# A change to a kernel

A Trainium2 kernel in Tile. Each change is traced through the code before it is run; then its result is given, and at the end why.

## The inputs

From the reference program:

~~~python
D_MODEL = 1024
BATCH = 1
SEQ = 512
DEPTH = 2
N_MIXERS = 2
N_GDN_LAYERS = (DEPTH + N_MIXERS - 1) // N_MIXERS
N_MLA_LAYERS = DEPTH // N_MIXERS
GDN_HEADS = 8
GDN_HEAD_DIM = 128
GDN_KEY_DIM = GDN_HEADS * GDN_HEAD_DIM
GDN_VALUE_DIM = GDN_HEADS * GDN_HEAD_DIM
GDN_CONV = 4
GDN_CHUNK = 64
GDN_IN = 2 * GDN_KEY_DIM + 2 * GDN_VALUE_DIM + 2 * GDN_HEADS
MLA_HEADS = 8
MLA_NOPE = 128
MLA_ROPE = 64
MLA_V = 128
MLA_Q_RANK = 384
MLA_KV_RANK = 256
MLA_IN = MLA_Q_RANK + MLA_KV_RANK + MLA_ROPE
ROPE_THETA = 10000.0
Q_BLOCK = 128
D_FF = ((8 * D_MODEL + 3 * 256 - 1) // (3 * 256)) * 256
N_MOD = 6
EPS = 1e-6
DEPTH_2 = 1
RET_HEADS = 4
RET_QK_DIM = 128
RET_V_DIM = 256
RET_CHUNK = 128
ATTN_Q_HEADS = 16
ATTN_KV_HEADS = 2
ATTN_HEAD_DIM = 64
WINDOW = 128
ATTN_BLOCK = 128
D_FF_2 = -(-8 * D_MODEL // (3 * 256)) * 256
RET_QK = RET_HEADS * RET_QK_DIM
RET_V = RET_HEADS * RET_V_DIM
ATTN_Q = ATTN_Q_HEADS * ATTN_HEAD_DIM
ATTN_KV = ATTN_KV_HEADS * ATTN_HEAD_DIM
def setup_inputs(seed=0):
    out = dict(first_inputs(seed))
    for name, value in second_inputs(seed + 1).items():
        if name != "x":
            out[name + "_2"] = value
    return out
def setup_inputs(seed=0):
    import zlib
    import numpy as np
    out = dict(_drawn_inputs(seed))
    spreads = {}
    factors = {'gdn_norm_g': 3.941,
     'mla_q_norm_g': 8.0,
     'mla_kv_norm_g': 7.739,
     'ln1_g_2': 3.765,
     'b_in_2': 2.796,
     'ret_norm_g_2': 8.0,
     'attn_sinks_2': 64.0,
     'ln2_g_2': 12.15,
     'lnf_g_2': 7.718}
    for name, (base, spread) in spreads.items():
        noise = np.random.default_rng([zlib.crc32(name.encode()), seed]).standard_normal(out[name].shape)
        drawn = base * np.exp(spread * noise) if base else spread * noise
        out[name] = __import__('jax').numpy.asarray(drawn.astype(out[name].dtype))
    for name, factor in factors.items():
        out[name] = (out[name] * factor).astype(out[name].dtype)
    return out
~~~

## The kernel

This version passes the check below. Parts that the changes do not touch are left out, as marked.

~~~python
import itertools
import math
from contextlib import ExitStack, nullcontext
import numpy as np
import concourse.bacc as bacc
import concourse.bass as bass
import concourse.tile as tile
from concourse import mybir
from concourse.bass_utils import run_bass_kernel_spmd
F32 = mybir.dt.float32
F32R = mybir.dt.float32r
I32 = mybir.dt.int32
# ... lines 13 to 16 left out
P = 128
T = 512
D = 1024
KD = 8
NC4 = 4
DFF = 2816
FGROUPS = ((0, 8), (8, 15), (15, 22))
EPS = 1e-6
NEG = -1e30
H1 = 8
def shape_constants():
    f32 = np.float32
    i = np.arange(P)
    c = {}
# ... lines 31 to 37 stand in the diff
    sq.append(np.where(i[None, :] > i[:, None], 0.0, NEG))
    c["c_sq"] = np.ascontiguousarray(np.stack(sq, 1).astype(f32))
    inv = (10000.0 ** (-np.arange(0, 64, 2) / 64)).astype(f32)
    cols = np.zeros((P, 2), f32)
    cols[:, 0] = inv[i % 32]
    cols[:, 1] = np.where((i // 32) % 2 == 0, -1.0, 1.0)
    c["c_col"] = cols
# ... lines 45 to 74 left out
def laid_out(inputs):
    a = {name: np.asarray(x) for name, x in inputs.items()}
    out = {name: a[name] for name in PLAIN}
    out["xT"] = a["x"][0].T.reshape(KD, P, T).transpose(1, 0, 2)
# ... lines 79 to 86 left out
    uq = a["mla_w_uq"].reshape(1, 384, H1, 192)
# ... lines 88 to 92 left out
class Weight:
    def __init__(self, ap, lo=0, hi=None):
        self.ap, self.lo, self.hi = ap, lo, ap.shape[2] if hi is None else hi
# ... lines 96 to 105 left out
HALF = (slice(0, T // 2), slice(T // 2, T))
def mm3(nc, ps, whi, wlo, hhi, hlo, first, last):
    nc.tensor.matmul(ps, whi, hhi, start=first, stop=False)
    nc.tensor.matmul(ps, whi, hlo, start=False, stop=False)
    nc.tensor.matmul(ps, wlo, hhi, start=False, stop=last)
class Loom:
    def __init__(self):
        self.t = 0.0
    def run(self, chains, filler, side=None, every=4):
        at = {g: self.t for g in chains}
        count, tries = 0, 0
        while at:
            ready = [g for g in at if at[g] <= self.t]
            for g in ready:
# ... lines 120 to 122 left out
                if r is END:
# ... lines 124 to 127 left out
            if ready:
                continue
            c = next(filler, END)
            if c is END or c is None:
# ... lines 132 to 134 left out
            else:
                self.t += c
                count, tries = count + 1, 0
                if side is not None and count % every == 0:
# ... lines 139 to 142 left out
def v4(a):
    return a.rearrange("p (c t) -> p c t", c=NC4)
def b4(a):
    return a.rearrange("p (c o) -> p c o", o=1).broadcast_to([P, NC4, P])
CS = [slice(c * P, (c + 1) * P) for c in range(NC4)]
class Norm:
    late = False
    def __init__(self, net, gain, shift=None, pre=None, fresh=None):
        self.net, self.gain, self.shift, self.pre = net, gain, shift, pre
        self.scales = [1.0] if pre is None else [1.0, pre]
# ... lines 153 to 155 left out
    def add(self, n, half=None):
        net, nc = self.net, self.net.nc
        cols = slice(0, T) if half is None else HALF[half]
        x = net.xT[n][:, cols]
        for i, s in enumerate(self.scales):
            sc = s if isinstance(s, float) else s[:, n:n + 1]
            if n == 0:
                nc.scalar.activation(self.acc[i][:, cols], x, AF.Square, scale=sc)
                continue
            sq = net.nm.tile([P, T], F32, name="sq", bufs=3)[:, cols]
            nc.scalar.activation(sq, x, AF.Square, scale=sc)
            if n == KD - 1:
                self.last[i] = sq
            else:
                (nc.gpsimd if half is None else nc.vector).tensor_tensor(self.acc[i][:, cols], self.acc[i][:, cols], sq, op=ALU.add)
    def sums(self, half):
        net, nc = self.net, self.net.nc
        ps = net.s("ssps")
        for i in range(len(self.scales)):
            for c in range(2):
                cs = CS[2 * half + c]
                o = ps[:, 2 * i + c:2 * i + c + 1]
                nc.tensor.matmul(o, self.acc[i][:, cs], net.ones[:, 0:1], start=True, stop=False)
                nc.tensor.matmul(o, self.last[i][:, CS[c]], net.ones[:, 0:1], start=False, stop=True)
        return ps
    def steps(self, half):
# ... lines 182 to 184 left out
        ps = self.sums(half)
# ... lines 186 to 188 left out
        for k in range(KD):
# ... lines 190 to 194 left out
            x = net.xT[k][:, cols]
            t = net.nm.tile([P, T // 2], F32, name="nt", bufs=4)
# ... lines 197 to 231 left out
    def add(self, n, half=None):
# ... lines 233 to 240 left out
        nc.scalar.activation(hi, x, AF.Copy, scale=g)
# ... lines 242 to 245 left out
        ps = self.sums(half)
# ... lines 247 to 255 left out
class Net:
    def __init__(self, tc, I, es):
        self.tc, self.nc, self.I, self.es = tc, tc.nc, I, es
        self.cst = self.pool("cst", 1, es)
        self.sm = self.pool("sm", 4, es)
        self.adp = self.pool("adp", 1, es)
        self.hp = self.pool("hp", 8, es)
        self.xp = self.pool("xp", KD, es)
        self.pp = self.pool("pp", 3, es, space=PSUM)
        self.sp = self.pool("sp", 5, es, space=PSUM)
        self.wide, self.turn, self.lopool, self.quick, self.behind = False, 0, False, False, None
        es.enter_context(tc.manual_schedule(engines={mybir.EngineType.PE}))
    def pool(self, name, bufs, es, **k):
        if k.get("space") is None:
            k["reuse_waits"] = "tile"
        return es.enter_context(self.tc.tile_pool(name=name, bufs=bufs, **k))
# ... lines 272 to 274 left out
    def first(self, gen, offset=300):
# ... lines 276 to 282 left out
        return self.xp.tile([P, T], F32, name=name, tag="x")
    def ps(self, name="ps"):
# ... lines 285 to 289 left out
    def s(self, name="sps"):
        self.turn += 1
        if self.wide and self.turn % 8 < 3:
            return self.bank(name)
        return self.sp.tile([P, T], F32, name=name, tag="sp")
    def constants(self):
        nc, I, cst = self.nc, self.I, self.cst
        self.ones = cst.tile([P, P + 232], F32, name="ones")[:, 0:P]
        nc.vector.memset(self.ones, 1.0)
        self.sq = cst.tile([P, 3, P], F32, name="c_sq")
        self.ident, self.triu, self.mneg_up = (self.sq[:, i, :] for i in range(3))
        col = cst.tile([P, 2], F32, name="c_col")
        nc.scalar.dma_start(col, I["c_col"])
        self.invf, self.ropesign = col[:, 0:1], col[:, 1:2]
    def W(self, name, layer=0):
        return Weight(self.I[name][layer])
    def start(self, pool, small, ab, specs):
        nc, I, sm = self.nc, self.I, self.sm
        xs, xt = [], []
        for k in range(0, KD, 2):
            xt.append(pool.tile([P, 2, T], F32, name="xt", bufs=4))
            nc.sync.dma_start(xt[-1], I["xT"][:, k:k + 2, :])
            xs.extend(xt[-1][:, i, :] for i in range(2))
        vec = self.cst.tile([P, NCOL], F32, name="columns")
        self.crow = self.cst.tile([P, D], F32, name="crow")
        nc.sync.dma_start(self.sq[:, 0, :], I["c_sq"][:, 0, :])
        nc.sync.dma_start(self.crow, I["c"].broadcast_to([P, D]))
        nc.sync.dma_start(vec, I["columns"])
        self.v, at = {}, 0
        for key, _, n in COLUMNS:
            self.v[key] = vec[:, at:at + n]
            at += n
        self.adab, self.bin = self.v["adab"], self.v["bin"]
        with self.tc.high_priority(offset=1000):
            acc = pool.tile([P, 2, T], F32, name="xacc")
            for k in range(NC4):
                sq = acc if k == 0 else pool.tile([P, 2, T], F32, name="xsq", bufs=3)
                if k < NC4 - 1:
                    nc.scalar.activation(sq, xt[k], AF.Square)
                else:
                    nc.vector.tensor_tensor(sq[:, 0, :], xt[k][:, 0, :], xt[k][:, 0, :], op=ALU.mult)
                    nc.scalar.activation(sq[:, 1, :], xt[k][:, 1, :], AF.Square)
# ... lines 332 to 338 left out
            for c in range(NC4):
                for i, x in enumerate((acc, sq)):
                    nc.tensor.matmul(sums[:, c:c + 1], x[:, 0, CS[c]], self.ones[:, 0:1], start=i == 0, stop=i == 1)
# ... lines 342 to 345 left out
            for c in range(NC4):
                if c % 2:
                    lasta = nc.scalar.activation(dg[:, c, :], self.ident, AF.Copy, scale=rs[:, c:c + 1])
# ... lines 349 to 353 left out
            nc.scalar.copy(row, ps)
        self.mod = self.cst.tile([P, 2, 6, KD], F32, name="mod")
        nc.scalar.activation(self.crow, self.crow, AF.Silu)
        self.dt = self.cst.tile([P, 2, H1], F32, name="dtb")
        nc.scalar.dma_start(self.dt[:, 0, :], I["gdn_dt_bias"].broadcast_to([P, H1]))
        nc.scalar.dma_start(self.dt[:, 1, :], I["gdn_a_log"].broadcast_to([P, H1]))
        self.na = self.cst.tile([P, H1], F32, name="na")
# ... lines 361 to 365 left out
        raw = self.cst.tile([P, 2, KD], F32, name="modraw")
# ... lines 367 to 370 left out
        def load(k):
            ws.append([pool.tile([P, D], F32, name="adaw", bufs=8) for _ in range(2)])
            for v, t in enumerate(ws[-1]):
                nc.sync.dma_start(t, I["ada_w"][0, 8 * v + k])
        def reduce(k):
            for v, t in enumerate(ws[k]):
                nc.vector.tensor_tensor_reduce(t, t, self.crow, 1.0, 0.0, ALU.mult, ALU.add, raw[:, v, k:k + 1])
        def columns(k):
            nc.vector.tensor_tensor(self.mod[:, 0, 0:2, k], raw[:, :, k], self.adab[:, 0:16].rearrange("p (v k) -> p v k", v=2)[:, :, k], op=ALU.add)
# ... lines 380 to 382 left out
        def upper(k):
# ... lines 384 to 386 left out
            nc.scalar.activation(hi, xs[k], AF.Identity, scale=g[:, k:k + 1], bias=self.mod[:, 0, 0, k:k + 1])
            nc.scalar.activation(xs[k], xs[k], AF.Identity, scale=g[:, k:k + 1], bias=self.mod[:, 0, 0, k:k + 1])
# ... lines 389 to 426 left out
        nc.scalar.dma_start(self.sq[:, 1:3, :], I["c_sq"][:, 1:3, :])
        nc.vector.tensor_scalar(self.convh, self.convh, 0.5, None, op0=ALU.mult)
        return h, pss[0], pss[1:]
    def rsqrt(self, x, n, out=None, name="rs"):
        nc, sm = self.nc, self.sm
        y = out if out is not None else sm.tile([P, n], F32, name=name + "y")
# ... lines 433 to 439 left out
    def ada(self, layer, vecs):
        nc = self.nc
        while self.behind is None:
            yield
        for v in vecs:
            raw = self.sm.tile([P, KD], F32, name="adaraw", bufs=2)
            for k in range(KD):
                wt = self.adp.tile([P, D], F32, name="adaw", bufs=2)
                nc.sync.dma_start(wt, self.I["ada_w"][layer, 8 * v + k])
                yield
                with self.tc.issue_after(self.behind):
                    nc.vector.tensor_tensor_reduce(wt, wt, self.crow, 1.0, 0.0, ALU.mult, ALU.add, raw[:, k:k + 1])
            o = (layer * 6 + v) * KD
            nc.vector.tensor_tensor(self.mod[:, layer, v, :], raw, self.adab[:, o:o + KD], op=ALU.add)
# ... lines 454 to 459 stand in the diff
        assert kc * n <= 1024
        raw = self.wr.tile([P, kc, n], F32, name="wraw", tag="wraw", align_bytes=self.align)
        at = 0
        for w in ws:
            nc.sync.dma_start(raw[:, :, at:at + w.shape[2]], w)
            at += w.shape[2]
        if self.align is None:
            hi, lo = (self.wp.tile([P, 1088], F32R, name=x, tag=x)[:, self.off:self.off + kc * n].rearrange("p (k n) -> p k n", k=kc) for x in ("whi", "wlo"))
        else:
            hi, lo = (self.wp.tile([P, kc, n], F32R, name=x, tag=x) for x in ("whi", "wlo"))
# ... lines 470 to 476 stand in the diff
        step = 1024 // n
        a, out = 0, ([], [])
        for m in range(-(-w.kn // step)):
            b = a + -(-(w.kn - a) // (-(-w.kn // step) - m))
            hi, lo = self.panel(w.tiles(a, b, c, n))
            out[0].extend(hi[:, i, :] for i in range(b - a))
            out[1].extend(lo[:, i, :] for i in range(b - a))
            a = b
        return out
    def proj(self, ps, wt, h, cols=slice(0, T), ks=None):
        n = len(wt[0])
        for k in range(n) if ks is None else ks:
# ... lines 489 to 515 left out
    def add_to_x(self, n, ps, gate, cols=slice(0, T)):
        x = self.xT[n][:, cols]
        if gate is None:
# ... lines 519 to 521 left out
    def residual(self, w, h, gate, norm, firsts=(), side=lambda: None, pre=None, nh=4):
        pre, wt, fw = pre or {}, {}, []
        loom, done, ready = Loom(), {}, {}
# ... lines 525 to 527 left out
        def get(n):
# ... lines 529 to 531 left out
            elif KD <= n < KD + len(firsts) and len(fw) == n - KD:
                fw.append(firsts[n - KD]())
            self.lopool, self.off = False, 0
        def products():
# ... lines 536 to 549 left out
            for half, cols in enumerate(HALF):
# ... lines 551 to 558 left out
                done[half] = loom.t + (3 if half else 1.2)
                if norm.late:
                    ready[half] = loom.t + 1.8
# ... lines 562 to 564 left out
            for half, cols in enumerate(HALF):
                while ready.get(half, 1e9) > loom.t:
# ... lines 567 to 571 left out
        def statistics(half):
            while done.get(half, 1e9) > loom.t:
                yield 0, 0.3
            yield from norm.steps(half)
            ready.setdefault(half, loom.t + 1.5)
        f = products()
        loom.run([self.first(statistics(0)), self.first(statistics(1))], f)
        loom.t += 10
# ... lines 580 to 584 left out
        ps = self.s(name)
        return [ps[:, 0:256], ps[:, 256:512]]
    def tr4(self, src):
        ps = self.s("trps")
        for cs in CS:
            self.nc.tensor.transpose(ps[:, cs], src[:, cs], self.ident)
        return ps
    def gdn_gates(self, pool, ps):
        nc, I = self.nc, self.I
        abT = self.g_gh("abT")[0:16, :]
        nc.vector.tensor_copy(abT, ps[0:16, :])
        ps = self.s("abps2")
        for c in range(NC4):
            nc.tensor.transpose(ps[:, 16 * c:16 * c + 16], abT[:, CS[c]], self.ident[:16, :16])
# ... lines 599 to 601 left out
        tl = lambda name: pool.tile([P, NC4, H1], F32, name=name)
        bc = lambda a: a.rearrange("p (o h) -> p o h", o=1).broadcast_to([P, NC4, H1])
# ... lines 604 to 618 left out
        nc.scalar.activation(beta, ab[:, :, 8:16], AF.Exp, scale=-1.0)
# ... lines 620 to 623 left out
        ps = self.s("gcps")
# ... lines 625 to 627 left out
        th = lambda name: pool.tile([P, H1, NC4], F32, name=name)
# ... lines 629 to 637 left out
    def gdn_conv(self, t1, ps, ch):
        nc = self.nc
        y, z = t1("cy"), t1("cz")
        if self.quick:
            ps, raw = t1("craw"), ps
            nc.scalar.copy(ps, raw)
        w = lambda i: self.convh[:, i, ch:ch + 1]
        nc.scalar.activation(y, ps, AF.Copy, scale=w(3))
        if ch >= 16:
            for i in (2, 1, 0):
                nc.vector.scalar_tensor_tensor(y[:, 3 - i:T], ps[:, 0:T - 3 + i], w(i), y[:, 3 - i:T], op0=ALU.mult, op1=ALU.add)
        else:
            nc.scalar.activation(z[:, 1:T], ps[:, 0:T - 1], AF.Copy, scale=w(2))
            nc.gpsimd.memset(z[:, 0:1], 0.0)
            nc.vector.scalar_tensor_tensor(y[:, 2:T], ps[:, 0:T - 2], w(1), y[:, 2:T], op0=ALU.mult, op1=ALU.add)
            nc.vector.scalar_tensor_tensor(z[:, 3:T], ps[:, 0:T - 3], w(0), z[:, 3:T], op0=ALU.mult, op1=ALU.add)
            nc.gpsimd.tensor_tensor(y, y, z, op=ALU.add)
        nc.scalar.activation(z, y, AF.Tanh)
        nc.vector.scalar_tensor_tensor(y, z, 1.0, y, op0=ALU.add, op1=ALU.mult)
        return y
    def gdn_keys(self, h, hl, q, k, lp, st):
# ... lines 659 to 661 left out
        for c in range(NC4):
            nc.tensor.matmul(rps[:, CS[c]], self.g_g[:, c, h:h + 1].broadcast_to([P, P]), self.triu, start=True, stop=True)
        dm = self.g_gh("at")
        nc.vector.tensor_tensor(v4(dm), v4(rps), self.mneg_up.rearrange("p (o t) -> p o t", o=1).broadcast_to([P, NC4, P]), op=ALU.add)
        st.qd = self.g_gh("qd")
        nc.scalar.activation(st.qd, rps, AF.Exp)
        for c, cs in enumerate(CS):
# ... lines 669 to 671 left out
        kps = self.tr4(k)
        ss = sm.tile([P, 2, NC4], F32, name="gss")
        junk = self.g_hd.tile([P, 2, T], mybir.dt.bfloat16, name="junk", tag="junk", bufs=1)
        for c, cs in enumerate(CS):
            nc.scalar.activation(junk[:, 0, cs], kps[:, cs], AF.Square, accum_out=ss[:, 0, c:c + 1])
        st.kraw = self.g_gh("kraw")
        nc.scalar.copy(st.kraw, kps)
        yield 0.43, 0
        qps = self.tr4(q)
        for c, cs in enumerate(CS):
# ... lines 682 to 691 left out
        st.nt, st.at = self.g_gh("nt"), dm
        nc.gpsimd.tensor_tensor(v4(st.nt), v4(dm), b4(b[:, 1, :]), op=ALU.mult)
        yield 0.43, 10
        for out, rhs in ((st.nt, k), (st.at, q)):
            ps = self.s("gps")
            for cs in CS:
                nc.tensor.matmul(ps[:, cs], k[:, cs], rhs[:, cs], start=True, stop=True)
            nc.vector.tensor_tensor(out, ps, out, op=ALU.mult)
            if out is st.nt:
                for b in range(4):
                    bs = slice(32 * b, 32 * b + 32)
                    nc.sync.dma_start(lp[16 * hl + 4 * b:16 * hl + 4 * b + 4].rearrange("c j i -> j c i"), v4(st.nt)[bs, :, bs])
            yield 0.85, 0
    def gdn_invert(self, n, lp, out):
# ... lines 706 to 709 left out
        xp = self.g_pr.tile([n, 1024], F32, name="xp")
# ... lines 711 to 713 left out
        for j in range(31):
# ... lines 715 to 717 left out
            for r, e in cut:
                a = e - r
                t = self.g_pr.tile([n, 160], F32, name="xt_", tag="xt_", bufs=2)[:, 0:a * m].rearrange("p (i m) -> p i m", i=a)
                nc.vector.tensor_tensor(t, l3[:, j, r:e].rearrange("p (i o) -> p i o", o=1).broadcast_to([n, a, m]),
                                        x3[:, j, 0:m].rearrange("p (o m) -> p o m", o=1).broadcast_to([n, a, m]), op=ALU.mult)
# ... lines 723 to 731 left out
    def gdn_fetch(self, hl, st, inv):
        st.x, st.xt = self.x("ix"), self.x("ixt")
        for dst, src in zip((st.x, st.xt), inv):
            self.nc.gpsimd.memset(dst, 0.0)
            for b in range(4):
                bs = slice(32 * b, 32 * b + 32)
                self.nc.sync.dma_start(v4(dst)[bs, :, bs], src[16 * hl + 4 * b:16 * hl + 4 * b + 4].rearrange("c i m -> i c m"))
    def gdn_head(self, h, st, v, sg, sc, scans, done):
        nc, sm = self.nc, self.sm
        t2 = self.g_t2
        eg, gl, egl = self.g_eg[:, h, :], self.g_gl[:, h, :], self.g_egl[:, h, :]
        b, nt, x, xt = st.b, st.nt, st.x, st.xt
        kg, kd, vt = t2("kg"), st.kraw, v
        def scaled(out, ps, col):
            for c, cs in enumerate(CS):
                nc.scalar.activation(out[:, cs], ps[:, cs], AF.Copy, scale=col[:, c:c + 1])
        scaled(kg, st.kraw, eg)
# ... lines 749 to 775 stand in the diff
        for cs in CS[1:]:
            nc.tensor.matmul(wps[:, cs], kg[:, cs], xt[:, cs], start=True, stop=True)
        u, wt = vt, kg
        scaled(u, ups, b[:, 0, :])
        nc.scalar.copy(wt[:, P:T], wps[:, P:T])
        yield 1.5, 1
        while self.scans >= scans():
# ... lines 783 to 786 left out
        for c, cs in enumerate(CS):
# ... lines 788 to 806 left out
        for c, cs in enumerate(CS):
# ... lines 808 to 811 left out
        scaled(ot, ops, rs)
        yield 0, 10
        otp = self.tr4(ot)
        o = self.g_gh("of")
        nc.vector.scalar_tensor_tensor(o, otp, self.g_gh_, sg, op0=ALU.mult, op1=ALU.mult)
# ... lines 817 to 819 left out
    def gdn(self):
        nc, I = self.nc, self.I
        w = self.W("gdn_w_in")
        R = dict(side="right")
        tile_ = lambda pool, tag: lambda name: pool.tile([P, T], F32, name=name, tag=tag)
        with ExitStack() as es, ExitStack() as e2, ExitStack() as e3:
            self.weights(es, 2, **R)
            wg = self.wr, self.wp
            with self.tc.tile_pool(name="start", bufs=1, **R) as sp:
                with self.tc.tile_pool(name="startw", bufs=4, **R) as self.wp, self.tc.tile_pool(name="startab", bufs=1, **R) as small:
                    h, abps, pss = self.start(sp, small, self.W("gdn_w_ab").tiles(0, KD, 0, 16),
                                              [(w, c) for c in (0, 1024, P, 1024 + P, 2 * P, 1024 + 2 * P)[:4]])
            self.wr, self.wp = wg
            gh, g1 = self.pool("gh", 25, es, **R), self.pool("gd1", 1, es, **R)
            self.g_t1 = self.g_t2 = tile_(self.pool("gt", 23, e2, **R), "gt")
# ... lines 835 to 842 stand in the diff
            loom = Loom()
            gates = self.gdn_gates(g1, abps)
            keyed, cut = [0], (0, H1)
# ... lines 846 to 861 stand in the diff
                when = lambda: keyed[0] >= i - 2
                return [(self.w(w, P * i), h, conv(("q", i), self.g_t1, i), when),
                        (self.w(w, 1024 + P * i), h, conv(("k", i), self.g_t1, 8 + i), when)]
            def vg(i):
                when = lambda: len(of) >= i - 6
                return [(self.w(w, 2048 + P * i), h, conv(("v", i), self.g_t2, 16 + i), when),
                        (self.w(w, 3072 + P * i), h, gate(i), when)]
# ... lines 869 to 872 left out
            order = [(qk, i) for i in range(2, H1)] + [(vg, i) for i in range(H1)]
            F = self.stream([t for make, i in order for t in make(i)])
            side = self.ada(0, (2, 3, 4))
            until = lambda *keys: all(ready.get(k, 1e9) <= loom.t for k in keys)
            def keys():
                yield 0, 7
                yield from self.first(gates, 300)
                for i in range(H1):
# ... lines 881 to 886 left out
                    yield from self.gdn_keys(i, i - cut[g], got.pop(("q", i)), got.pop(("k", i)), lps[g], sts[i])
# ... lines 888 to 892 left out
            def invert():
                for g in range(len(cut) - 1):
# ... lines 895 to 897 left out
                    self.quick = True
                    yield 0, 4
                    yield from self.gdn_invert(16 * (cut[g + 1] - cut[g]), lps[g], inv[g])
                    self.quick = False
                    ready["inv", g] = loom.t + 10
            def heads(first):
                def fetch(i):
# ... lines 905 to 909 left out
                    ready["x", i] = loom.t + 6
                while todo:
# ... lines 912 to 914 left out
                    if ("x", i) not in ready:
# ... lines 916 to 920 left out
                    for n, r in enumerate(self.gdn_head(i, sts[i], got.pop(("v", i)), got.pop(("g", i)), scb[0][:, CS[first]], scans, lambda o: split(i, o))):
                        yield r
                        if n == 11 and todo and ("x", todo[0]) not in ready:
                            fetch(todo[0])
            def rest():
                while True:
                    r = next(F, END)
                    if r is END:
# ... lines 929 to 933 left out
            def split(i, o):
                hi, lo = (gh.tile([P, T], F32R, name=x, tag="gh") for x in ("ohi", "olo"))
                self.split(hi, lo, o)
                oh[i], of[i], ready["o", i] = (hi, lo), True, loom.t + 2
            self.xT = [None] * KD
            pre, wo = {}, self.W("gdn_w_out")
            def load_x():
                for k in range(KD):
                    self.xT[k] = self.x("xT")
                    nc.sync.dma_start(self.xT[k], I["xT"][:, k, :])
            def spare(n):
                wt = ([], [])
                for j in range(2):
                    raw = self.g_t2("oraw").rearrange("p (k n) -> p k n", k=4)
                    nc.sync.dma_start(raw, wo.tiles(4 * j, 4 * j + 4, n * P, P)[0])
                    hi, lo = (self.g_t2(x).bitcast(F32R).rearrange("p (k n) -> p k n", k=4) for x in ("owh", "owl"))
                    self.split(hi, lo, raw)
# ... lines 951 to 953 left out
            def tail():
# ... lines 955 to 959 left out
                for k in range(KD):
                    while not until(("o", k)):
                        if len(ns) == 2 and len(of) > 4:
                            ns.append(2)
                            pre[2] = [spare(2), self.ps("ops"), KD]
                            for kk in range(k):
                                product(2, kk)
                                yield Q3
                        elif len(of) > 5 and 3 not in pre:
                            pre[3] = [spare(3), None, 0]
                        elif self.xT[0] is None and len(of) > 2:
                            load_x()
                        else:
                            yield None
                    for n in ns:
                        product(n, k)
                        yield Q3
            fill = rest()
            todo = list(range(H1))
            scb, self.scans, self.wide = [], 0, False
            scans = lambda: 2
            loom.run([self.first(heads(i), 100) for i in range(LANES)] + [self.first(keys(), 600), self.first(invert(), 100)], fill, side, 2)
            loom.t += 100
# ... lines 983 to 988 left out
            if self.xT[0] is None:
# ... lines 990 to 993 left out
    def ffn_weights(self, l):
        names = ("gate", "up", "down")
# ... lines 996 to 999 left out
    def ffn(self, l, before, first, gate, norm, firsts, side=None):
        nc, h = self.nc, before.h
        wg, wu, wd = self.ffn_weights(l)
        with ExitStack() as es:
            fa, fs = self.pool("ffa", 8, es), self.pool("ffs", 2, es)
            sg, a = {}, None
            def gate_done(c):
                def done(ps):
                    sg[c] = fs.tile([P, T], F32, name="fsg")
                    if before.late:
                        nc.vector.tensor_tensor(sg[c], ps, before.row, op=ALU.mult)
                        nc.scalar.activation(sg[c], sg[c], AF.Silu)
                        nc.gpsimd.tensor_tensor(sg[c], sg[c], before.row, op=ALU.mult)
                    else:
                        nc.scalar.activation(sg[c], ps, AF.Silu)
                return done
            def up_done(c, a):
                def done(ps):
                    ar = fs.tile([P, T], F32, name="far")
                    self.behind = nc.vector.tensor_tensor(ar, ps, sg.pop(c), op=ALU.mult).ins
# ... lines 1020 to 1034 left out
            for n, _ in enumerate(self.stream(specs[len(first):])):
                if side is not None and n % 5 == 0:
                    next(side, None)
            if side is not None:
# ... lines 1039 to 1042 left out
    def rope_tables(self, t):
        nc, I = self.nc, self.I
# ... lines 1045 to 1047 left out
        nc.sync.dma_start(pi, I["positions"].broadcast_to([P, T]))
# ... lines 1049 to 1084 left out
    def latent_norm(self, xs, gain, width, out):
# ... lines 1086 to 1091 left out
        ps = self.s("lnps")
        for c, cs in enumerate(CS):
# ... lines 1094 to 1110 left out
    def mla(self, h, first, gate, norm, firsts):
        nc, I, sm = self.nc, self.I, self.sm
        scale = 192.0 ** -0.5
        with ExitStack() as es:
# ... lines 1115 to 1117 left out
            mask = self.pool("mmask", 1, es).tile([P, T], F32, name="mask")
            dgs = self.pool("mdg", 4, es)
            nc.gpsimd.memset(mask[:, 0:384], 0.0)
            nc.scalar.dma_start(mask[:, 384:512], I["c_sq"][:, 3, :])
            loom, ready = Loom(), {}
            until = lambda *keys: all(ready.get(k, 1e9) <= loom.t for k in keys)
            cq, ckv, hkv, hq = [], [t("ckv"), t("ckv")], ([tr("kvh"), tr("kvh")], [tr("kvl"), tr("kvl")]), ([], [])
            for c, ps in zip(ckv, first):
                nc.scalar.copy(c, ps)
            kr = t("kr")
            nc.scalar.copy(kr, first[2])
            self.rotate(t, kr, 32, self.cos, self.sin)
            def latent(ps):
                cq.append(t("cq"))
                nc.scalar.copy(cq[-1], ps)
                if len(cq) == 3:
                    ready["cq"] = loom.t + 1
            def norms():
                yield from self.latent_norm(ckv, self.v["mkv"], 256, hkv)
                ready["hkv"] = loom.t + 2
# ... lines 1138 to 1147 left out
            kn, v, qn, qr, opsum, of, oh, left = {}, {}, {}, {}, {}, {}, {}, [4] * H1
# ... lines 1149 to 1202 left out
            def attend():
                while units:
# ... lines 1205 to 1225 left out
                    for j, tp in zip(two, self.two(qi, "mtp")):
# ... lines 1227 to 1229 left out
                        ((nc.scalar.copy, nc.vector.tensor_copy)[j])(pts[j][:, 0:nk], tp[:, 0:nk])
                    yield 0.214 * (qi + 1), 1.2
                    for j in two:
# ... lines 1233 to 1235 left out
                        for kj in range(qi + 1):
                            vt = v[p, kj // 2][:, 256 * (kj % 2) + P * j:256 * (kj % 2) + P * (j + 1)]
                            nc.tensor.matmul(opsum[hh][:, qs], vt, pts[j][:, CS[kj]], start=kj == 0, stop=kj == qi)
# ... lines 1239 to 1245 left out
            loom.run([self.first(norms(), 300)] + [self.first(attend(), 300) for _ in range(2)], f)
            loom.t += 100
# ... lines 1248 to 1255 left out
    def ret_head(self, hh, t, c, q, k, v, sg, bank, done):
        nc, sm = self.nc, self.sm
        kt = self.tr4(k)
        kd = t("rkd")
        nc.scalar.activation(kd, kt, AF.Copy, scale=c.kdec[:, hh:hh + 1])
        sps = self.s("rsc")
        for cs in CS:
            nc.tensor.matmul(sps[:, cs], k[:, cs], q[:, cs], start=True, stop=True)
        st = t("rst_")
        bc = lambda a: a[:, hh, :].rearrange("p (o t) -> p o t", o=1).broadcast_to([P, NC4, P])
        nc.vector.tensor_tensor(v4(st), v4(sps), bc(c.intra), op=ALU.mult)
        nc.gpsimd.tensor_tensor(v4(q), v4(q), bc(c.qdec), op=ALU.mult)
# ... lines 1268 to 1271 left out
        for i, cs in enumerate(CS):
# ... lines 1273 to 1296 left out
        for i in range(NC4):
            half = slice(256 * (i % 2), 256 * (i % 2) + 256)
            o, y = ops[i // 2][:, half], yn[i // 2][:, half]
            if i % 2:
                nc.scalar.activation(y, o, AF.Identity, scale=rs[:, i:i + 1], bias=var[:, 1, i:i + 1])
# ... lines 1302 to 1304 left out
        for j in range(2):
            tp = self.s("rtp")
            for i, cs in enumerate(CS):
# ... lines 1308 to 1310 left out
            nc.vector.scalar_tensor_tensor(sg[j], tp, c.rgh[:, f:f + 1], sg[j], op0=ALU.mult, op1=ALU.mult)
            done(sg[j])
            yield 0.43, 0
    def swa_tile(self, i, t, c, q, bank, done):
        nc, sm = self.nc, self.sm
        g, rows = i // 4, (slice(0, 64), slice(64, 128))
        sink = c.sink[:, 2 * i:2 * i + 2].rearrange("p (e o) -> p e o", o=1).broadcast_to([P, 2, 2])
        o = bank("so")
        for u in range(2):
            at = [(x, 256 * x + (0 if 2 * u + x else P), 256 * x + 256) for x in range(2)]
            sc = [self.s("ssc"), self.s("ssc")]
            for x, a, z in at:
                b = 2 * u + x
                for e in range(2):
                    nc.tensor.matmul(sc[e][:, a:z], q[rows[e], CS[b]], c.kdup[g][rows[e], (b + 1) * P - (z - a):(b + 1) * P], start=True, stop=True)
# ... lines 1326 to 1328 left out
            for e in range(2):
                for x, a, z in at:
                    nc.vector.tensor_tensor_reduce(ex[e][:, a:z], sc[e][:, a:z], c.mask[:, 256 - (z - a):256], 1.0, NEG, ALU.add, ALU.max, m[:, e, x:x + 1])
            nc.vector.scalar_tensor_tensor(m, m, 0.125, sink, op0=ALU.mult, op1=ALU.max)
            nc.vector.tensor_scalar(nm, m, -1.0, None, op0=ALU.mult)
            for e in range(2):
                for x, a, z in at:
                    nc.scalar.activation(ex[e][:, a:z], ex[e][:, a:z], AF.Exp, bias=nm[:, e, x:x + 1], scale=0.125, accum_out=su[:, e, x:x + 1])
# ... lines 1337 to 1341 left out
            for e in range(2):
                for x, a, z in at:
                    if e:
                        nc.vector.tensor_scalar(ex[e][:, a:z], ex[e][:, a:z], rs[:, e, x:x + 1], None, op0=ALU.mult)
                    else:
                        nc.scalar.activation(ex[e][:, a:z], ex[e][:, a:z], AF.Copy, scale=rs[:, e, x:x + 1])
            yield 0.0017 * sum(2 * (z - a) for _, a, z in at) / 2, 10
            pt = []
            for e in range(2):
# ... lines 1351 to 1356 left out
                (nc.vector.tensor_copy if e else nc.scalar.copy)(pt[e][:, a:T], tp[:, a:T])
            yield 0.107 * (8 if u else 6), 1.5
            for x, a, z in at:
                b = 2 * u + x
                for y in range(a, z, P):
                    kc = b + 1 - (z - y) // P
                    for e in range(2):
                        nc.tensor.matmul(o[rows[e], CS[b]], c.vt[:, kc * P + 64 * g:kc * P + 64 * g + 64], pt[e][:, y:y + P],
# ... lines 1365 to 1367 left out
    def block2(self, before, first, norm, firsts):
        nc, I, sm, h = self.nc, self.I, self.sm, before.h
        w = self.W("w_in_2")
        with ExitStack() as es:
# ... lines 1372 to 1378 left out
            for k in range(KD):
                nc.sync.dma_start(away[:, k, :], self.xT[k])
# ... lines 1381 to 1383 left out
            for i in range(2):
                x = self.adp.tile([P, 2, T], F32, name="tab", tag="adaw", bufs=2)
                nc.scalar.dma_start(x, I["c_rope"][:, 2 * i:2 * i + 2, :])
# ... lines 1387 to 1390 left out
            nc.vector.tensor_scalar(c.rgh, self.v["ret"], 0.5, None, op0=ALU.mult)
            c.kdec = load("kdec", 4, I["c_kdec"])
            c.sink = load("sink", 16, I["attn_sinks_2"].broadcast_to([P, 16]))
            c.intra, c.qdec = (t(x).rearrange("p (h t) -> p h t", h=4) for x in ("intra", "qdec"))
            nc.scalar.dma_start(c.intra, I["c_intra"])
            nc.scalar.dma_start(c.qdec, I["c_qdec"].rearrange("(o h) t -> o h t", o=1).broadcast_to([P, 4, P]))
            brv = [t("brv"), t("brv")]
# ... lines 1398 to 1404 stand in the diff
            oa, ob, raw = ([], []), ([None] * KD, [None] * KD), {}
            mg, th = [None] * KD, {}
            def biased(name, ps, b):
                x = t(name)
                nc.vector.tensor_tensor(x, ps, before.row, op=ALU.mult)
                nc.scalar.activation(x, x, AF.Identity, bias=self.bin[:, b:b + 1])
                return x
            def rot(key, b, half):
                def done(ps):
                    o = 0 if half == 64 else 2
                    got[key], ready[key] = self.rotate(t, biased("rx", ps, b), half, tab[o], tab[o + 1]), loom.t + 15
                return done
            def silu(hh, j):
                def done(ps):
# ... lines 1419 to 1421 left out
                    nc.scalar.activation(s, y, AF.Tanh, scale=0.5)
                    nc.vector.scalar_tensor_tensor(s, s, 1.0, y, op0=ALU.add, op1=ALU.mult)
                    got["g", hh, j], ready["g", hh, j] = s, loom.t + 2
                return done
            def values(hh):
# ... lines 1427 to 1433 left out
                def products(g):
                    def run(ps, wt):
                        for i in range(2):
                            cs = CS[2 * g + i]
# ... lines 1438 to 1442 left out
                def done(g):
                    def run(ps):
                        x = t("rv")
                        for i in range(2):
                            a = slice(256 * i, 256 * (i + 1))
                            nc.vector.scalar_tensor_tensor(x[:, a], ps[:, a], before.col[:, 2 * g + i:2 * g + i + 1],
                                                           brv[hh // 2][:, 256 * (hh % 2):256 * (hh % 2 + 1)], op0=ALU.mult, op1=ALU.add)
                        got["v", hh, g], ready["v", hh, g] = x, loom.t + 1.5
                    return run
                return [(weights, products(g), done(g)) for g in range(2)]
            def gate(key, b):
                def done(ps):
                    th[key] = t("gth")
                    nc.vector.tensor_tensor(th[key], ps, before.row, op=ALU.mult)
                    nc.scalar.activation(th[key], th[key], AF.Tanh, bias=binh[:, b:b + 1], scale=0.5)
                return (self.w(w, b * P), h, done)
            def branch_a(n):
                def done(ps):
                    mg[n] = self.x("mg")
                    nc.vector.scalar_tensor_tensor(mg[n], th.pop(("a", n)), 1.0, ps, op0=ALU.add, op1=ALU.mult)
                    if n == KD - 1:
                        del oa[0][:], oa[1][:]
                        for i in list(raw):
                            halves(i, raw.pop(i))
                return (self.w(self.W("w_ret_out_2"), n * P), oa, done, lambda: len(oa[0]) == KD)
            mh = ([], [])
            def branch_b(n):
                def done(ps):
# ... lines 1471 to 1477 left out
                    self.xT[n] = self.x("xT")
                    nc.sync.dma_start(self.xT[n], away[:, n, :])
                return (self.w(self.W("w_attn_out_2"), n * P), ob, done, lambda: all(ob[0]))
# ... lines 1481 to 1483 left out
            def swa_out(i):
                def done(ps):
                    if oa[0]:
                        raw[i] = t("sof")
                        nc.scalar.copy(raw[i], ps)
# ... lines 1489 to 1502 left out
            def vals(ps):
                x = biased("sv", ps, 33)
                ready["sv"] = loom.t + 1
                got["sv"] = x
# ... lines 1507 to 1530 left out
            def chain(bank):
                while heads:
# ... lines 1533 to 1535 left out
                    yield from self.ret_head(hh, t, c, got.pop(("q", hh)), got.pop(("k", hh)), [got.pop(("v", hh, g)) for g in range(2)],
                                             [got.pop(("g", hh, j)) for j in range(2)], bank, ret_out)
                while tiles:
# ... lines 1539 to 1541 left out
                    if "sv" in got:
                        vps = self.tr4(got.pop("sv"))
                        c.vt = t("svt")
                        nc.vector.tensor_copy(c.vt, vps)
                        yield 0.43, 1
                    yield from self.swa_tile(i, t, c, got.pop(("sq", i)), bank, swa_out(i))
            self.wide = False
            loom.run([self.first(chain(bank), 200) for bank in (self.bank, self.s)], f)
            loom.t += 100
# ... lines 1551 to 1572 left out
            row = net.nm.tile([P, T // 2], F32, name="nt", bufs=4)
# ... lines 1574 to 1617 left out
def kernel(**inputs):
    nc = bacc.Bacc("TRN2", target_bir_lowering=False, num_devices=1)
    arrays, I = {}, {}
    for name, a in {**laid_out(inputs), **shape_constants()}.items():
        arrays[f"in_{name}_dram"] = a
        I[name] = nc.dram_tensor(f"in_{name}_dram", a.shape, mybir.dt.from_np(a.dtype), kind="ExternalInput").ap()
# ... lines 1624 to 1628 left out
~~~

## The check

Each version is built for the chip and then run in the instruction-level simulator with its race detector on. The run must end, and the outputs must be finite and agree with the reference within bounds. A version can fail by a data race, a semaphore race, a deadlock, NaN or inf, wrong values, a read of memory that it has not written, or a refusal by the build. The simulator fills memory that was never written with NaN and refuses most reads of bytes that still belong to an earlier tile. Tile gives a tile its slot at its first write; tiles of one tag take their slots in the order in which the code first writes them, while other ready work may be reordered; a deadlock over slots is found when the kernel is built.

## Change 1, to the kernel above

~~~diff
--- before.py
+++ after.py
@@ -31,7 +31,7 @@
     sq = [np.eye(P), (i[:, None] <= i[None, :]) * 1.0]
     sq.append(np.where(i[:, None] <= i[None, :], 0.0, NEG))
     sq.append(np.where(i[None, :] <= i[:, None], 0.0, NEG))
-    for s in (32, 64):
+    for s in (32,):
         same = (i[:, None] // (2 * s)) == (i[None, :] // (2 * s))
         low = ((i[:, None] // s) % 2 == 1) & ((i[None, :] // s) % 2 == 0)
         sq.append((same & low) * 1.0)
@@ -454,6 +454,8 @@
     def split(self, dst_hi, dst_lo, raw, pool=False):
         self.nc.scalar.copy(dst_hi, raw)
         (self.nc.gpsimd if pool else self.nc.vector).tensor_tensor(dst_lo, raw, dst_hi.bitcast(F32), op=ALU.subtract)
+    def ahead(self):
+        return self.tc.high_priority(offset=1000) if self.quick else nullcontext()
     def panel(self, ws):
         nc = self.nc
         kc, n = ws[0].shape[1], sum(w.shape[2] for w in ws)
@@ -470,7 +472,7 @@
         parts = 2 if kc > 1 else 1
         cut = [kc * i // parts for i in range(parts + 1)]
         for a, b in zip(cut, cut[1:]):
-            with self.tc.high_priority(offset=1000) if self.quick else nullcontext():
+            with self.ahead():
                 self.split(hi[:, a:b, :], lo[:, a:b, :], raw[:, a:b, :], pool=self.lopool)
         return hi, lo
     def cols(self, w, c=0, n=P):
@@ -749,27 +751,35 @@
         last = nc.vector.tensor_tensor(v4(kd), v4(st.kraw), b4(egl), op=ALU.mult)
         if h == 0:
             self.behind = last.ins
-        m4 = lambda i: self.lev[:, i, :].rearrange("p (o t) -> p o t", o=1).broadcast_to([P, NC4, P])
-        for lv in range(2):
-            y = t2("iy")
-            yps = self.s("yps")
-            for cs in CS:
-                nc.tensor.matmul(yps[:, cs], nt[:, cs], x[:, cs], start=True, stop=True)
-            nc.vector.tensor_tensor(v4(y), v4(yps), m4(lv), op=ALU.mult)
-            if lv == 0:
-                vps = self.tr4(v)
-                scaled(vt, vps, b[:, 2, :])
-            yield 1.3, 1.8
-            if lv == 0:
-                p1 = self.s("p1")
-                for cs in CS:
-                    nc.tensor.matmul(p1[:, cs], xt[:, cs], y[:, cs], start=True, stop=True)
-                nc.vector.tensor_tensor(x, p1, x, op=ALU.add)
-            p2 = self.s("p2")
-            for cs in CS:
-                nc.tensor.matmul(p2[:, cs], y[:, cs], xt[:, cs], start=True, stop=True)
-            nc.vector.tensor_tensor(xt, p2, xt, op=ALU.add)
-            yield 1.3, 1.8
+        y = t2("iy")
+        yps = self.s("yps")
+        for cs in CS:
+            nc.tensor.matmul(yps[:, cs], nt[:, cs], x[:, cs], start=True, stop=True)
+        nc.vector.tensor_tensor(v4(y), v4(yps), self.lev.rearrange("p (o t) -> p o t", o=1).broadcast_to([P, NC4, P]), op=ALU.mult)
+        vps = self.tr4(v)
+        scaled(vt, vps, b[:, 2, :])
+        yield 1.3, 1.8
+        p1 = self.s("p1")
+        for cs in CS:
+            nc.tensor.matmul(p1[:, cs], xt[:, cs], y[:, cs], start=True, stop=True)
+        nc.vector.tensor_tensor(x, p1, x, op=ALU.add)
+        p2 = self.s("p2")
+        for cs in CS:
+            nc.tensor.matmul(p2[:, cs], y[:, cs], xt[:, cs], start=True, stop=True)
+        nc.vector.tensor_tensor(xt, p2, xt, op=ALU.add)
+        yield 1.7, 1.8
+        up, low = slice(0, 64), slice(64, P)
+        y2 = t2("iy")
+        yps = self.s("yps")
+        for cs in CS:
+            nc.tensor.matmul(yps[low, cs][:, up], nt[up, cs][:, low], x[up, cs][:, up], start=True, stop=True)
+        nc.vector.tensor_copy(v4(y2)[low, :, up], v4(yps)[low, :, up])
+        yield 0.5, 1.2
+        p2 = self.s("p2")
+        for cs in CS:
+            nc.tensor.matmul(p2[up, cs][:, up], y2[low, cs][:, up], xt[low, cs][:, low], start=True, stop=True)
+        nc.vector.tensor_tensor(v4(xt)[up, :, low], v4(p2)[up, :, up], v4(xt)[up, :, low], op=ALU.add)
+        yield 0.5, 1.2
         ups, wps = self.s("ups"), self.s("wps")
         for cs in CS:
             nc.tensor.matmul(ups[:, cs], xt[:, cs], vt[:, cs], start=True, stop=True)
@@ -835,8 +845,8 @@
             self.g_hd, self.g_pr = self.pool("ghd", 2, e2, **R), self.pool("gpr", 1, e3, **R)
             self.g_dr = gdr = self.pool("gdr", 2, es, space=bass.MemoryType.DRAM)
             self.g_gh = tile_(gh, "gh")
-            self.lev = g1.tile([P, 2 * P + 24], F32, name="lev")[:, 0:2 * P].rearrange("p (l n) -> p l n", l=2)
-            nc.scalar.dma_start(self.lev, I["c_sq"][:, 4:6, :])
+            self.lev = g1.tile([P, 2 * P + 24], F32, name="lev")[:, 0:P]
+            nc.scalar.dma_start(self.lev, I["c_sq"][:, 4, :])
             self.g_gh_ = g1.tile([P, 1], F32, name="gh_")
             nc.vector.tensor_scalar(self.g_gh_, self.v["gdn"], 0.5, None, op0=ALU.mult)
             got, ready, sts, of, lps, inv = {}, {}, {}, {}, {}, {0: [], 1: []}
@@ -846,16 +856,18 @@
             group = lambda i: int(i >= cut[1])
             def conv(key, t, ch):
                 def done(ps):
-                    got[key], ready[key] = self.gdn_conv(t, ps, ch), loom.t + 8
+                    with nullcontext():
+                        got[key], ready[key] = self.gdn_conv(t, ps, ch), loom.t + 8
                 return done
             def gate(i):
                 def done(ps):
                     sg = self.g_t2("sg")
-                    if self.quick:
-                        ps, raw = self.g_t2("graw"), ps
-                        nc.scalar.copy(ps, raw)
-                    nc.scalar.activation(sg, ps, AF.Tanh, scale=0.5)
-                    nc.vector.scalar_tensor_tensor(sg, sg, 1.0, ps, op0=ALU.add, op1=ALU.mult)
+                    with nullcontext():
+                        if self.quick:
+                            ps, raw = self.g_t2("graw"), ps
+                            nc.scalar.copy(ps, raw)
+                        nc.scalar.activation(sg, ps, AF.Tanh, scale=0.5)
+                        nc.vector.scalar_tensor_tensor(sg, sg, 1.0, ps, op0=ALU.add, op1=ALU.mult)
                     got["g", i], ready["g", i] = sg, loom.t + 3
                 return done
             def qk(i):
@@ -1398,7 +1410,7 @@
             for j in range(2):
                 nc.scalar.dma_start(brv[j], I["b_in_2"][:, 1024 + T * j:1024 + T * (j + 1)].broadcast_to([P, T]))
             c.mask = ctile("smask", 256)
-            nc.scalar.dma_start(c.mask[:, 0:P], I["c_sq"][:, 6, :])
+            nc.scalar.dma_start(c.mask[:, 0:P], I["c_sq"][:, 5, :])
             nc.scalar.dma_start(c.mask[:, P:256], I["c_sq"][:, 3, :])
             loom, got, ready = Loom(), {}, {}
             until = lambda *keys: all(ready.get(k, 1e9) <= loom.t for k in keys)
~~~

### Trace

1. Hunks in order.
 - `shape_constants`: the loop over `(32, 64)` becomes `(32,)`, so `c_sq` has one matrix fewer.
 - New method `ahead`, and `panel` uses it.
 - `gdn_head`: the two-trip `lv` loop is unrolled. The second level now uses 64x64 quarters of `nt`, `x`, `y2`, `xt` and the PSUM tiles `yps` and `p2`. Two yield costs shrink and one grows.
 - `self.lev` is a [P,128] view, loaded from `c_sq[:, 4, :]`.
 - `conv` and `gate` bodies are wrapped in `nullcontext()`.
 - `c.mask` loads index 5 in place of 6.

2. Indices of `c_sq`. The list starts with `np.eye(P)` and triu (0, 1), then the two NEG matrices (2, 3), then one level matrix (4). The append just after the loop, `np.where(i[None, :] > i[:, None], 0.0, NEG)`, becomes 5. Before, the levels were 4 and 5 and this one was 6. Printed readers: `[:, 0, :]`, `[:, 1:3, :]`, `[:, 3, :]` twice, 4 and 5. All stay in range and mean what they meant. The DRAM tensor takes its shape from `a.shape`, so no constant disagrees.

3. `ahead` returns the same expression that `panel` held, with `nullcontext` imported at the top. The wrappers in `conv` and `gate` do nothing. In `gate`, `ps, raw = self.g_t2("graw"), ps` still rebinds the parameter of `done`, since a `with` opens no scope. The order of allocation is unchanged.

4. `self.lev`: the tile is still [P, 280], so no space moves. `[:, 0:P]` is [128,128], and the DMA source `c_sq[:, 4, :]` is [128,128]. The mask operand is rearranged with o=1 and broadcast to [P, NC4, P], the same form as `self.mneg_up`. Its writer is this DMA, under the same tile, so the dependency is tracked. `m4` is gone; its printed uses went with it. Lines of `gdn_head` further on are left out, and nothing printed reads a second level.

5. First level, compared with the old lv=0. Old: `yps = nt^T x`, mask, tr4(v), scale, yield, p1, add to x, p2, add to xt, yield. New: the same statements in the same order, with only the cost 1.7 for 1.3. Both p1 and p2 read `xt` before the vector add changes it, and p2 reads the same `y`. Nothing differs in value.

6. Second level, product one. Can 64 contraction rows replace 128? The element needed is y[i,j] with i in 64..127 and j in 0..63, the sum over k of nt[k,i] x[k,j]. `gdn_fetch` zeroes x by `memset(dst, 0.0)` and fills only 32x32 diagonal blocks. Level one adds xt^T y with y masked by `same & low` for s=32, so it stays inside 64-blocks. Hence x[k,j] is zero for k at or above 64 when j is below 64. The new `nt[up, cs][:, low]` and `x[up, cs][:, up]` give exactly that sum. The old s=64 mask kept precisely row low, column up with factor 1.0, so dropping the multiply changes no value.

7. Shapes for cs = CS[0]: stationary [64,64] at partition 0, columns 64..127; moving [64,64] at partition 0, columns 0..63; output `yps[low, 0:128][:, 0:64]`, partitions 64..127, columns 0..63. For CS[3] the columns are 384..447. The row tile is 0 and the column tile is 64, both allowed starts. The Trainium skill's TensorE page takes the row position from the operands' start partition and the column position from the output's, and both operands here start at 0.

8. Second level, product two. Old: p2[a,b] = sum over k of y[k,a] xt[k,b], where y is nonzero only for k low, a up. xt[k,b] with k low is nonzero only for b low, by the same block argument as in step 6. So only (a up, b low) receives anything. New: `y2[low, cs][:, up]` stationary and `xt[low, cs][:, low]` moving, both at partition 64; the output is `p2[up, cs][:, up]`, partitions 0..63, columns 0..63 of each chunk. The column index is shifted: p2 column j stands for b = 64+j. Does the reader know? `nc.vector.tensor_tensor(v4(xt)[up, :, low], v4(p2)[up, :, up], v4(xt)[up, :, low], op=ALU.add)` pairs column j of p2 with 64+j of xt. That is the right pairing.

9. Unwritten bytes. y2 is a fresh "iy" tile in tag gt with only [64:128, chunk columns 0:64] written, by `tensor_copy(v4(y2)[low, :, up], ...)`. Its single printed reader is `y2[low, cs][:, up]`, the same region for all four chunks. yps is read only at [low, :, up], all four pieces of which are written. p2 is read only at [up, :, up], also written. xt's lower-left quarter keeps the memset zeros, and the full `xt[:, cs]` in `ups` reads initialised data everywhere.

10. PSUM flags. Each of the four matmuls has `start=True` into one bank, so each clears the bits of that bank on two quadrants, as the skill's PSUM page says: bits and not data. Every output is a single matmul, so earlier columns remain. Could different row tiles meet in one bank? All writes of yps come from row tile 0 and all of p2 from row tile 64; these are separate tiles, and a slot passes on only after its reader. The bank is not shared between row tiles at one time.

11. Vector operands. The copy has PSUM input and SBUF output, fp32. The add has one PSUM and one SBUF input, both from partition 0, so there is no second PSUM input and no pair of SBUF inputs in different quadrants. Output and input of the in-place add are the same pattern. PE's reads of `xt[low]` precede it through tracked dependencies.

12. Allocation order. `self.s` calls per head in the changed stretch: before, yps, vps, p1, p2, yps, p2; after, the same six. `t2("iy")` twice before and after. Yields: four before, four after, so, for an equal number of yields in `while self.scans >= scans()`, `if n == 11` in `heads` still fires at the same point of the head, and the fetch sees the same slots.

13. Loom time. Costs were 4 x 1.3 = 5.2 and are 1.3 + 1.7 + 0.5 + 0.5 = 4.0, with the last two latencies 1.2. The interleaving of heads, fillers and keys in the traced code therefore shifts. Could this shift tie up tag gt, 23 slots, or five PSUM slots? The `when` guards count finished heads and keys (`len(of) >= i - 6`, `keyed[0] >= i - 2`), not time, which bounds the live tiles. Parts of `Loom.run` and `heads` are left out, so a slot cycle cannot be excluded from the printed lines; none is shown.

14. Weighing. No data, index or legality fault was found. The riskiest new access is the quarter read of `p2`, closed by the matching `v4(p2)[up, :, up]` against `v4(xt)[up, :, low]`. The remaining doubt is a slot deadlock from the altered interleaving. The forecast is that the version passes.

Verdict before the run: it passes the check (chance of passing: 86 in 100).

### Result

The version deadlocked.

~~~text
DeadlockException: Deadlock detected!
Tile adaw_4597 (needed by I-4598, InstDMACopy from kernel.py::448) is waiting for a slot of tag 'adaw' (without tag= or offset=, a tile's tag is its name) of pool 'adp' (bufs=2); all of that tag's slots are held by adaw_4542, adaw_4568.
Tile ix_3491 (needed by I-3493, InstMemset from kernel.py::737) is waiting for a slot of tag 'x' of pool 'xp' (bufs=8); all of that tag's slots are held by xT_3428, xT_3430, xT_3432, xT_3434, xT_3436, xT_3438, xT_3440, xT_3442.
If the tiles on a line above must be live at the same time, raise bufs= for their tag or give some of them another tag.
  line 1637, in kernel: with tile.TileContext(nc) as tc:
~~~

## Trying a fix

Tile `ix_3491`, the `memset` in `gdn_fetch`, needs a slot of tag `x`, and all eight slots are held by `xT_3428` to `xT_3442`, the eight tiles of `load_x`. Those tiles stay live past the heads, so a fetch written after `load_x` can never get a slot. `tail` guards `load_x` only by `len(of) > 2`, a count of finished heads, which leaves up to five heads unfinished, some of them possibly unfetched. The new yields, 1.3, 1.7, 0.5 and 0.5 with shorter latencies in place of four times 1.3, likely moved that moment ahead of a fetch. The `adaw` line, tiles 4542, 4568 and 4597, comes later in the code and is likely a consequence. The repair must put every fetch before `load_x`. Guarding the call in `tail` does so for any timing; restoring the costs would only restore luck.

~~~diff
--- before.py
+++ after.py
@@ -980,5 +980,5 @@
                         elif len(of) > 5 and 3 not in pre:
                             pre[3] = [spare(3), None, 0]
-                        elif self.xT[0] is None and len(of) > 2:
+                        elif self.xT[0] is None and len(of) > 2 and all(("x", i) in ready for i in range(H1)):
                             load_x()
                         else:
~~~

`fetch` sets `ready["x", i]`, so once all eight keys exist every `ix` and `ixt` tile has been written in the code before the first `xT`. The heads do not read `xT`, so they can end and free its slots. If the guard never opens in `tail`, the later `if self.xT[0] is None:` likely loads x. The risk is a second slot cycle hidden by the first, or a stall in the left-out part of `Loom.run`; both look small. Chance of passing: 86 in 100.

The patched version passed the check.

The run confirms that with this guard the build finds no slot cycle and the check passes; it was not run on a chip. It does not test the yields as trigger. What `fetch` does first, and that the heads leave `xT` alone, rest partly on left-out lines. "comes later in the code" fits tile numbers only: line 448 stands before 737. The patch cures the fault and gives up only loading x before the last fetch. "The repair must put every fetch before `load_x`" is stricter than the message, which also offers a larger `bufs=` or another tag.

## Why change 1 failed

The rule comes from the slot statement under "The check": tiles of one tag get slots in code order, and a cycle stops the build. A tile that waits for a slot must not be needed before that slot's holder can be released. Before the change nothing in the printed code enforced this for tag `x`: the guard was equally weak, and as far as the printed lines show only the Loom timing put the last fetch ahead of `load_x`.

On a chip. The build stops while the instructions are being ordered, so no program exists and nothing reaches a chip.

The trace in hindsight. Step 13 went wrong. It rightly saw that the interleaving shifts, but asked only about "tag gt, 23 slots, or five PSUM slots", and answered with "The `when` guards count finished heads and keys". Those guards cover the streamed projections only. Tag `x` was not counted, and `load_x` in `tail` was not visited, although the pool's `KD` slots, the two tiles of a fetch and the eight of `load_x` are all printed.

The `elif` that calls `load_x` is tried when `until(("o", k))` is false and neither branch above it is taken. `until` compares with `loom.t`, so the yield costs help decide when it fires. "none is shown" is therefore too strong: the weak guard stood in the printed lines.

Step 12 is too strong as well. The fetch at `n == 11` keeps its place inside a head only if the yields in `while self.scans >= scans()` stay equal in number, and "the fetch sees the same slots" does not follow, because `load_x` runs from another generator. The algebra of steps 6 and 8 and the six `self.s` calls hold on recount, and the patched version, which keeps the quarter products, passed.

To carry over. When a change alters yield costs or latencies in generators interleaved by simulated time, list every tag shared between them and check that each bulk allocation has slots of its own, or is guarded by the allocations that must precede it or by a count that bounds the live tiles to the slots, not by a count of finished work that only timing relates to them.
